# A change to a kernel

A Trainium2 kernel in raw Bass. Each change is traced through the code before it is run; then its result is given, and at the end why.

## The inputs

From the reference program:

~~~python
D_MODEL = 1024
BATCH = 1
SEQ = 512
DEPTH = 1
DEC_BATCH = 8
DEC_SEQ = 1
PAST_LEN = 4096
PAGE_SIZE = 128
SSM_GROUP_CH = 16
SSM_GROUPS = 24
SSM_DIM = SSM_GROUPS * SSM_GROUP_CH
SSM_STATE = 64
N_HEADS = 8
HEAD_DIM = 64
KV_HEADS = 2
ATTN_DIM = N_HEADS * HEAD_DIM
KV_DIM = KV_HEADS * HEAD_DIM
CMP_BLOCK = 32
CMP_HIDDEN = 64
SEL_BLOCK = 64
N_SELECT = 8
WINDOW = 512
QUERY_BLOCK = 128
FORCE_BONUS = 1e4
CONV_DIM = 384
CONV_WIDTH = 3
N_EXPERT_GROUPS = 4
EXPERTS_PER_GROUP = 4
N_EXPERTS = N_EXPERT_GROUPS * EXPERTS_PER_GROUP
TOP_K = 2
D_FF_EXPERT = 256
RMS_EPS = 1e-6
N_IN = SSM_DIM + ATTN_DIM + 6 * KV_DIM + 3 * N_HEADS + 3 * CONV_DIM + 3 * D_MODEL
kernel_name = "hybrid_s5_nsa_shortconv_hiermoe_step"
~~~

The reference program's inputs, by name, type and shape:

~~~text
x_prompt: float32 [1, 512, 1024]
x_sample: float32 [8, 1, 1024]
cache_kv: float32 [1, 320, 128, 4, 2, 64]
page_table: int32 [8, 32]
cache_win: float32 [1, 8, 512, 2, 2, 64]
state_ssm: float32 [1, 8, 24, 64, 2]
state_conv: float32 [1, 8, 2, 384]
norm_attn_g: float32 [1, 1024]
w_in: float32 [1, 1024, 5912]
ssm_a_re: float32 [1, 24, 64]
ssm_a_im: float32 [1, 24, 64]
ssm_log_dt: float32 [1, 24]
ssm_b_re: float32 [1, 24, 64, 16]
ssm_b_im: float32 [1, 24, 64, 16]
ssm_c_re: float32 [1, 24, 16, 64]
ssm_c_im: float32 [1, 24, 16, 64]
ssm_d: float32 [1, 384]
ssm_w_glu: float32 [1, 384, 384]
ssm_b_glu: float32 [1, 384]
cmp_pe: float32 [1, 2, 32, 64]
cmp_w1: float32 [1, 2, 2048, 64]
cmp_w2: float32 [1, 2, 64, 64]
conv_w: float32 [1, 3, 384]
w_br_ssm: float32 [1, 384, 1024]
w_br_attn: float32 [1, 512, 1024]
w_br_conv: float32 [1, 384, 1024]
w_out: float32 [1, 1024, 1024]
norm_ffn_g: float32 [1, 1024]
w_router_group: float32 [1, 1024, 4]
b_router_group: float32 [1, 4]
w_router_expert: float32 [1, 1024, 16]
b_router_expert: float32 [1, 16]
moe_w_gate: float32 [1, 16, 1024, 256]
moe_w_up: float32 [1, 16, 1024, 256]
moe_w_down: float32 [1, 16, 256, 1024]
norm_final_g: float32 [1024]
~~~

## The kernel

This version passes the check below. Parts that the changes do not touch are left out, as marked.

~~~python
from contextlib import ExitStack
import numpy as np
import concourse.bass as bass
from concourse import mybir
from concourse.alu_op_type import AluOpType as ALU
F32 = mybir.dt.float32
F32R = mybir.dt.float32r
I32 = mybir.dt.int32
U32 = mybir.dt.uint32
ACT = mybir.ActivationFunctionType
AX_X = mybir.AxisListType.X
P = 128
D = 1024
KD = D // P
SEQ = 512
NB = 8
T = SEQ + NB
HALF = T // 2
PAST = 4096
PAGE = 128
PAGES = PAST // PAGE
HD = 64
HEADS = 8
KVH = 2
GRP = HEADS // KVH
CB = 32
NCB = PAST // CB
SELB = 64
WINDOW = 512
SLOTS = 8
SG = 24
SC = 16
ST = SG * SC // P
SN = SG * 64 // P
N_EXP = 16
FF = 256
EPS = 1e-6
TURN = 4096
SIN_SCALE = 6.2831850
HUGE = 1e30
N_POOL = 320
N_STORED = 3
BRANCH_K = (3, 3, 4)
Z_U, Z_Q, Z_KV, Z_CB, Z_CC, Z_CX = 0, 3, 7, 13, 16, 19
NZ = 22
CHUNKS = ((0, HALF), (HALF, T))
def cody_waite(x, bits):
    parts = []
    for _ in range(2):
        m, e = np.frexp(x)
        part = float(np.ldexp(np.round(m * 2.0**bits), e - bits))
        parts.append(part)
        x = x - part
    return parts + [float(x)]
class Chain:
    def __init__(self, engine, sem):
        self.engine, self.sem, self.n = engine, sem, 0
    def __call__(self, ins):
        self.n += 1
        ins.then_inc(self.sem, 1)
        self.engine.wait_ge(self.sem, self.n)
def constants():
# ... lines 63 to 76 left out
    return {
# ... lines 78 to 89 left out
        "iota": np.tile(np.arange(PAGES), (P, 1)),
        "group": np.stack([g, g == 0, g == 1], 1),
        "npos": np.tile(-at, (P, 1)),
        "rank": np.tile([4.0, 3.0, 2.0, 1.0], (P, 1)),
# ... lines 94 to 100 left out
def pack():
    at, n, rows_ = {}, 0, {}
    for name, v in constants().items():
        v = v.reshape(v.shape[0], -1).astype(np.float32)
        at[name], rows_[name] = (n, n + v.shape[1]), v
        n += v.shape[1]
    out = np.zeros((P, n), np.float32)
    for name, (a, b) in at.items():
        out[0:rows_[name].shape[0], a:b] = rows_[name]
    return at, n, out
CST, CST_N, CST_ARRAY = pack()
def build(nc, io):
    ctx = ExitStack()
    with ctx:
        mixers = ExitStack()
        def sb(name, shape, dt=F32, stack=ctx):
            return stack.enter_context(nc.sbuf_tensor(name, shape, dt))
        def sem(name):
            return ctx.enter_context(nc.semaphore(name))
        bank = [ctx.enter_context(nc.psum_tensor(f"bank{i}", [P, 512], F32)) for i in range(8)]
        H = sb("H", [P, KD, T], stack=mixers)
        Z = sb("Z", [P, NZ, T], stack=mixers)
        W_RING = sb("W_RING", [P, 2, KD, P], stack=mixers)
        CMP = sb("CMP", [P, 2, PAGES * 256], stack=mixers)
        X = CMP[:, 1, 0:KD * T].rearrange("p (k t) -> p k t", k=KD)
        WORK = sb("WORK", [P, 12, 512], stack=mixers)
        TWICE = sb("TWICE", [P, 3200], stack=mixers)
        tvec = TWICE[:, 0:SEQ]
        w_glu = TWICE[:, 512:1664].rearrange("p (k n) -> p k n", k=ST)
        BT = TWICE[:, 1664:2432].rearrange("p (c r n) -> p c r n", c=ST, r=2)
        CT = TWICE[:, 2432:3200].rearrange("p (i r n) -> p i r n", i=SN, r=2)
        VC = TWICE[:, 0:1024].rearrange("p (b n) -> p b n", b=NB)
        CB2 = TWICE[:, 1024:2064].rearrange("p (e t) -> p e t", e=2)
        QN = TWICE[0:NB, 2064:2576]
        sm = TWICE[:, 2576:3088]
        AUX = sb("AUX", [P, 4 * T], stack=mixers)
        mixers.close()
        HL = sb("HL", [P, KD, T], F32R)
        GL1 = sb("GL1", [P, 2, KD, FF], F32R)
        sb("gap_z0", [P, 8 * T - 4096])
        AL = [sb(f"AL{j}", [P, 2, T], F32R) for j in range(2)]
# ... lines 142 to 146 left out
        WL = [sb(f"WL{j}", [P, 2, D], F32R) for j in range(2)]
# ... lines 148 to 151 left out
        HH = sb("HH", [P, KD, T], F32R)
# ... lines 153 to 161 left out
        GL, AH = [GL0, GL1], [AH0, AH1]
        GH = [[GH0[:, 0], GH0[:, 1]], [GH1_GATE[:], GH1_UP[:]]]
        WH = [[WH0[:, 0], WH0[:, 1]], [WH1_0[:], WH1_1[:]]]
        def wide(x):
            return x.bitcast(F32)
# ... lines 167 to 211 left out
        WF = WORK[:, :, :].rearrange("p a b -> p (a b)")
        ZF = Z[:, :, :].rearrange("p a b -> p (a b)")
        def cc(name, rows=P):
            a, b = CST[name]
            return cst[0:rows, a:b]
        identity = cc("ident")
        KCT = ZF[:, 20 * T:20 * T + 1024].rearrange("p (b n) -> p b n", b=NB)
        XPT = W_RING[:, :, :, :].rearrange("p w k n -> p w (k n)")
        tmpx = XPT[:, 0].rearrange("p (k s n) -> p k s n", k=2, s=2)
        XP = XPT[:, 1].rearrange("p (k g r b) -> p k g r b", k=2, g=2, r=16)
        VN = WF[:, 0:1024].rearrange("p (b k n) -> p b k n", b=2, k=4)
        Sb = [WF[:, 1024 + 512 * j:1536 + 512 * j] for j in range(2)]
        Ex = [WF[:, 2048 + 512 * j:2560 + 512 * j] for j in range(2)]
        PT = [WF[:, 3072 + 512 * j:3584 + 512 * j] for j in range(2)]
        SCc, PTC, VB, YN = (WF[:, 4096 + 512 * j:4608 + 512 * j] for j in range(4))
        M = WF[:, 0:KD * T].rearrange("p (n t) -> p n t", n=KD)
        KG, VG = (CMP[:, 0, 4096 * j:4096 * (j + 1)] for j in range(2))
        KW, VW = (CMP[:, 1, 4096 * j:4096 * (j + 1)] for j in range(2))
        KVT = [[KG, VG], [KW, VW]]
        LATE = WF[:, KD * T:]
        QR = LATE[:, 0:256].rearrange("p (m d) -> p m d", m=GRP)
        SE = LATE[:, 256:768].rearrange("p (b m n) -> p b m n", b=2, m=GRP)
        O2 = LATE[:, 768:1280].rearrange("p (b m d) -> p b m d", b=2, m=GRP)
        KN = LATE[0:NB, 1280:1792].rearrange("p (s n) -> p s n", s=4)
        rt = LATE[0:104, 0:240].rearrange("p (a j k) -> p a j k", a=12, j=5)
        comb = LATE[0:104, 240:320].rearrange("p (j e) -> p j e", j=5)
        lg = LATE[0:104, 320:420].rearrange("p (j e) -> p j e", j=5)
        stT = TWICE[0:2 * GRP, 1024:1280].rearrange("p (a n) -> p a n", a=2)
        cu = rstd[:]
        HID = W_RING[:, 0, 0:4, :].rearrange("p (b k) n -> p b (k n)", b=2)
        combT = ZF[0:N_EXP, 12 * T:13 * T]
        WB = ZF[:, 20 * T:20 * T + 1024].rearrange("p (s k n) -> p s k n", s=2, k=4)
        SG = AUX[:, 0:2 * T].rearrange("p (s t) -> p s t", s=2)
        BB = AUX[:, 2 * T:4 * T].rearrange("p (s t) -> p s t", s=2)
        GU = [r.rearrange("p (w k f) -> p w k f", w=2, k=KD) for r in (CMP[:, 0, 0:4096], ZF[:, 0:4096])]
        WD = [CMP[:, 0, 4096 + 2048 * j:6144 + 2048 * j].rearrange("p (f n) -> p f n", f=2) for j in range(2)]
        A = [ZF[:, (8 + 2 * j) * T:(10 + 2 * j) * T].rearrange("p (f t) -> p f t", f=2) for j in range(2)]
        PROD = ZF[:, 3 * T:3 * T + 4096]
# ... lines 250 to 312 left out
        x_again, mo_done, mo_ready, win_stored = sem("x_again"), sem("mo_done"), sem("mo_ready"), sem("win_stored")
        lg_done, rx_ready, re_ready, comb_ready, ct_done, ct_ready, comb_stored = (
            sem(n) for n in ("lg_done", "rx_ready", "re_ready", "comb_ready", "ct_done", "ct_ready", "comb_stored"))
        gu_in, wd_in, cb_in = ([sem(f"{n}{j}") for j in range(2)] for n in ("gu_in", "wd_in", "cb_in"))
        gu_done, silu_ready, up_ready, a_ready, dn_done, dn_ready = (
            sem(n) for n in ("gu_done", "silu_ready", "up_ready", "a_ready", "dn_done", "dn_ready"))
        hh_ready, hl_ready, gh_ready, gl_ready, wh_ready, wl_ready, ah_ready, al_ready = (
            sem(n) for n in ("hh_ready", "hl_ready", "gh_ready", "gl_ready", "wh_ready", "wl_ready", "ah_ready",
# ... lines 321 to 333 left out
        def par(k, i=None):
            return spar[:, k, :] if i is None else spar[:, k, i:i + 1]
        beside = [[t for t in (3 + 2 * i, 4 + 2 * i) if t < NZ] for i in range(SN)]
        N_UNITS = 64
        def unit(n):
            return n // 16, n // 8 % 2, n % 8, (n // 16 + 1) * P
        block = ctx.enter_context(nc.Block())
        def load_pages(engine, s, b, first, groups, arrived, later):
            with engine.Fori(0, groups) as i:
                at = [engine.value_load(ptab[0:1, bass.ds(s * PAGES + first + 8 * i + 2 * j, 1)], min_val=0,
                                        max_val=N_POOL - 1) for j in range(4)]
                if later:
                    engine.wait_ge(hid_done, s)
                for j in range(4):
                    engine.dma_start(CMP[:, b, bass.ds((first + 8 * i + 2 * j) * 256, 256)],
                                     io["cmp"][bass.ds(at[j], 1)].rearrange("o p n -> p (o n)")).then_inc(arrived, 16)
        @block.sync
        def _(sp):
# ... lines 352 to 359 left out
            for t in range(NZ):
# ... lines 361 to 368 left out
                if t == 1:
# ... lines 370 to 379 left out
                    sp.dma_start(pt8[:], io["pt8"]).then_inc(cst_in, 16)
            with sp.Fori(1, 4) as i:
                for b in range(2):
                    load_pages(sp, 2 * i + b, b, 0, PAGES // 8, pages_in[b], True)
# ... lines 384 to 390 left out
            def new_row(sem_, dst, s, pos):
                for g in range(KVH):
                    sp.dma_start(dst[SLOTS * g + SLOTS - 1::16, pos * HD:pos * HD + HD],
                                 KN[:, s, g * HD:g * HD + HD]).then_inc(sem_, 16)
# ... lines 395 to 399 left out
            sp.wait_ge(qs_done, 1)
            def merge_loads(br, first):
                nk = BRANCH_K[br]
                with sp.Fori(first, 4) as i:
                    for b in range(2):
                        q = 8 * br + 2 * i + b
                        if br or first:
                            sp.wait_ge(mz_done, q - 1)
                            sp.wait_ge(mb_done, q - 1)
                        sp.dma_start(W_RING[:, b], io["w_m"][bass.ds(q, 1)].rearrange("o p k n -> p (o k) n"))\
                            .then_inc(w_in[b], 16)
                        sp.dma_start(WB[:, b, 0:nk], io[f"w_b{br}"][bass.ds(2 * i + b, 1)]
                                     .rearrange("o p k n -> p (o k) n")).then_inc(wb_in[b], 16)
# ... lines 413 to 431 left out
            for b in range(2):
                sp.wait_ge(mz_done, 23 + b)
                sp.dma_start(W_RING[:, b], io["w_o"][b]).then_inc(w_in[b], 16)
            with sp.Fori(1, 4) as i:
                for b in range(2):
                    sp.wait_ge(mo_done, 2 * i)
# ... lines 438 to 441 left out
            sp.dma_start(WD[1], io["w_d"][1]).then_inc(wd_in[1], 16)
            sp.wait_ge(ct_ready, 2)
            sp.dma_start(io["comb"], combT).then_inc(comb_stored, 16)
            sp.wait_ge(comb_stored, 16)
            def comb_load(b, e):
                sp.dma_start(CB2[:, b, :], io["comb"][bass.ds(e, 1), :].to_broadcast([P, T])).then_inc(cb_in[b], 16)
            comb_load(0, 0)
            comb_load(1, 1)
            with sp.Fori(1, N_EXP // 2) as i:
                for b in range(2):
                    e = 2 * i + b
# ... lines 453 to 465 left out
        def _(pool):
# ... lines 467 to 505 left out
            pool.dma_start(io["o_hlast"], hlast[:]).then_inc(stored, 16)
            with pool.Fori(1, 4) as i:
                for b in range(2):
                    load_pages(pool, 2 * i + b, b, 1, PAGES // 8, odd_pages_in[b], True)
# ... lines 510 to 518 left out
            for br in range(3):
                with pool.Fori(0, 4) as i:
                    for b in range(2):
                        q = 8 * br + 2 * i + b
                        pool.wait_ge(mb_ready, q + 2)
                        out = M[:, bass.ds(2 * i + b, 1), :].rearrange("p o t -> p (o t)")
                        if br == 0:
                            pool.tensor_tensor(out, SG[:, b], BB[:, b], ALU.mult).then_inc(mm_ready, 1)
                        else:
                            pool.tensor_tensor(SG[:, b], SG[:, b], BB[:, b], ALU.mult).then_inc(pool_step, 1)
                            pool.wait_ge(pool_step, step.n + 8 * (br - 1) + 2 * i + b + 1)
                            pool.tensor_tensor(out, out, SG[:, b], ALU.add).then_inc(mm_ready, 1)
            pool.wait_ge(lg_done, 1)
            for k in range(KD):
                pool.wait_ge(hh_ready, k + 1)
                pool.tensor_tensor(HL[:, k, :], H[:, k, :], wide(HH[:, k, :]), ALU.subtract).then_inc(hl_ready, 1)
            with pool.Fori(0, N_EXP // 2) as i:
                for b in range(2):
                    e = 2 * i + b
# ... lines 538 to 549 left out
        def rms_scalar(act, n, src):
            for k in range(KD):
                act.activation(H[:, k, :], src(k), ACT.Square).then_inc(sq_ready, 1)
            act.wait_ge(ms_ready, n + 1)
            for c, (a, b) in enumerate(CHUNKS):
                act.activation(rstd[:, a:b], bank[c][:, 0:HALF], ACT.Sqrt, bias=epsb[:],
                               scale=1.0 / D).then_inc(rms_ready, 1)
        def rms_tensor(pe, n):
            for k in range(KD):
                pe.wait_ge(sq_ready, KD * n + k + 1)
                for c, (a, b) in enumerate(CHUNKS):
                    mm = pe.matmul(bank[c][:, 0:HALF], ones[:], H[:, k, a:b], start=(k == 0), stop=(k == KD - 1))
            mm.then_inc(ms_ready, 1)
        def rms_vector(dve, step, n, src, dst):
            dve.wait_ge(rms_ready, 2 * (n + 1))
            step(dve.reciprocal(rstd[:], rstd[:]))
            for k in range(KD):
                dve.scalar_tensor_tensor(dst(k), src(k), gains[:, n, k:k + 1], rstd[:], ALU.mult,
                                         ALU.mult).then_inc(norm_ready, 1)
        @block.scalar
        def _(act):
# ... lines 571 to 573 left out
            def z_copy(t):
                act.wait_ge(z_done, t + 1)
                for c, (a, b) in enumerate(CHUNKS):
                    mm = act.activation(Z[:, t, a:b], bank[2 * (t % 2) + c][:, 0:HALF], ACT.Copy,
                                        scale=HD**-0.5 if Z_Q <= t < Z_KV else 1.0)
                mm.then_inc(z_ready, 1)
            def sincos(u, a, s, c, n):
                act.wait_ge(ang_ready, n)
                act.activation(s, u, ACT.Sin, scale=SIN_SCALE).then_inc(trig_ready, 1)
                act.activation(c, a, ACT.Sin, scale=-SIN_SCALE, bias=halfpi[:]).then_inc(trig_ready, 1)
# ... lines 584 to 634 left out
            def pt_copy(n):
                L = unit(n)[3]
                act.wait_ge(t_done, n + 1)
                if n >= 2:
                    act.wait_ge(pv_done, n - 1)
                act.activation(PT[n % 2][:, 0:L], bank[2 + n % 2][:, 0:L], ACT.Copy).then_inc(pt_ready, 1)
            def yt_copy(qt):
                act.wait_ge(yt_done, qt + 1)
                act.activation(Z[:, Z_CC:Z_CC + GRP, qt * P:(qt + 1) * P],
                               bank[7][:, :].rearrange("p (m q) -> p m q", m=GRP), ACT.Copy).then_inc(yt_ready, 1)
            def hid_gelu(smp):
                act.wait_ge(hid_done, smp + 2)
                act.wait_ge(kc_done, smp + 1)
                act.activation(HID[:, smp % 2, :], bank[7][:, 0:2 * NCB], ACT.Gelu_apprx_tanh, bias=cbias[:])\
                    .then_inc(hid_ready, 1)
            def kc_copy(smp):
                act.wait_ge(kc_done, smp + 2)
                act.activation(KCT[:, smp, :], bank[7][:, 2 * NCB:3 * NCB], ACT.Copy).then_inc(kc_ready, 1)
                act.activation(VC[:, smp, :], bank[7][:, 3 * NCB:4 * NCB], ACT.Copy).then_inc(kc_ready, 1)
            for n in range(N_UNITS):
                qt, br, pos, L = unit(n)
                at = n % 16
                act.wait_ge(sb_ready, n + 1)
                if n >= 2:
                    act.wait_ge(t_done, n - 1)
                act.activation(Ex[n % 2][:, 0:L], Sb[n % 2][:, 0:L], ACT.Exp, bias=nmax[:, n:n + 1],
                               accum_out=lsum[:, n:n + 1]).then_inc(e_ready, 1)
                if n >= 1:
                    pt_copy(n - 1)
                if at == 0 and qt:
                    hid_gelu(2 * qt - 1)
                if at == 1 and qt:
                    kc_copy(2 * qt - 1)
                if at == 3 and qt:
                    yt_copy(qt - 1)
                if at == 9:
                    hid_gelu(2 * qt)
                if at == 10:
                    kc_copy(2 * qt)
            pt_copy(N_UNITS - 1)
            hid_gelu(NB - 1)
            kc_copy(NB - 1)
            yt_copy(3)
            act.wait_ge(ss_ready, 1)
            act.activation(sm[0:64, 64:192], sm[0:64, 64:192], ACT.Exp, bias=small[0:64, 0:1],
                           accum_out=small[0:64, 1:2]).then_inc(es_ready, 1)
            act.sem_inc(mz_ready, 1)
            act.sem_inc(mb_ready, 1)
            def merge_copies(br):
                with act.Fori(0, 4) as i:
                    for b in range(2):
                        q = 8 * br + 2 * i + b
                        act.wait_ge(mz_done, q + 1)
                        act.wait_ge(mm_ready, q + 1)
                        for c, (lo, hi_) in enumerate(CHUNKS):
                            mm = act.activation(SG[:, b, lo:hi_], bank[c][:, 0:HALF], ACT.Sigmoid)
                        mm.then_inc(mz_ready, 1)
                        act.wait_ge(mb_done, q + 1)
                        for c, (lo, hi_) in enumerate(CHUNKS):
                            mm = act.activation(BB[:, b, lo:hi_], bank[2 + c][:, 0:HALF], ACT.Copy)
                        mm.then_inc(mb_ready, 1)
            def chunk_exp(n):
                act.wait_ge(se_ready, n + 1)
                act.activation(SE[:, 1 - n].rearrange("p m n -> p (m n)"), SE[:, 1 - n].rearrange("p m n -> p (m n)"),
                               ACT.Exp).then_inc(ex_ready, 1)
            merge_copies(0)
            chunk_exp(0)
            merge_copies(1)
            chunk_exp(1)
            act.wait_ge(w8_ready, 1)
            act.activation(stT[:, 0, :], stT[:, 0, :], ACT.Exp).then_inc(ew_ready, 1)
            merge_copies(2)
            def gu_high(b, uses):
                act.wait_ge(gu_in[b], 16 * uses)
                for w in range(2):
                    act.activation(GH[b][w], GU[b][:, w], ACT.Copy).then_inc(gh_ready, 1)
            act.wait_ge(mm_ready, 26)
            gu_high(0, 1)
            act.wait_ge(mo_ready, KD + 2)
            act.wait_ge(mz_done, 24)
            rms_scalar(act, 1, lambda k: X[:, k, :])
            for k in range(KD):
                act.wait_ge(norm_ready, KD + k + 1)
                act.activation(HH[:, k, :], H[:, k, :], ACT.Copy).then_inc(hh_ready, 1)
            act.wait_ge(rx_ready, 1)
            act.activation(rt[:, 0], rt[:, 0], ACT.Exp).then_inc(re_ready, 1)
            act.wait_ge(rx_ready, 2)
            act.activation(rt[:, 1], rt[:, 1], ACT.Exp).then_inc(re_ready, 1)
            def silu(e, b, f):
                act.wait_ge(gu_done, 2 * e + f + 1)
                if f == 0:
                    act.wait_ge(dn_ready, 8 * e + 1)
                for c, (lo, hi_) in enumerate(CHUNKS):
                    mm = act.activation(A[b][:, f, lo:hi_], bank[4 * ((b + f) % 2) + c][:, 0:HALF], ACT.Silu)
                mm.then_inc(silu_ready, 1)
            def down_high(e, b, uses):
                act.wait_ge(wd_in[b], 16 * uses)
                for f in range(2):
                    act.activation(WH[b][f], WD[b][:, f, :], ACT.Copy).then_inc(wh_ready, 1)
                for f in range(2):
                    act.wait_ge(a_ready, 2 * e + f + 1)
                    act.activation(AH[b][:, f, :], A[b][:, f, :], ACT.Copy).then_inc(ah_ready, 1)
            with act.Fori(0, N_EXP // 2 - 1) as i:
                for b in range(2):
                    silu(2 * i + b, b, 0)
                    gu_high(1 - b, i + 1 + b)
                    silu(2 * i + b, b, 1)
                    down_high(2 * i + b, b, i + 1)
            silu(N_EXP - 2, 0, 0)
            gu_high(1, N_EXP // 2)
            silu(N_EXP - 2, 0, 1)
            down_high(N_EXP - 2, 0, N_EXP // 2)
            silu(N_EXP - 1, 1, 0)
            silu(N_EXP - 1, 1, 1)
            down_high(N_EXP - 1, 1, N_EXP // 2)
            act.wait_ge(dn_ready, 8 * N_EXP + 9)
            rms_scalar(act, 2, lambda k: X[:, k, :])
        @block.vector
        def _(dve):
# ... lines 754 to 776 left out
            def angle(i):
                if i >= 1:
                    dve.wait_ge(trig_ready, 4 + 2 * i)
                step(dve.tensor_scalar(kint, tvec, par(MH, i), None, ALU.mult))
                step(dve.scalar_tensor_tensor(kf, tvec, par(MH, i), kint, ALU.mult, ALU.subtract))
                step(dve.scalar_tensor_tensor(uu, tvec, par(RR, i), kf, ALU.mult, ALU.add))
                step(dve.tensor_scalar(kint, uu, 1.0, None, ALU.mult))
                step(dve.tensor_tensor(uu, uu, kint, ALU.subtract))
                step(dve.scalar_tensor_tensor(au, uu, -1.0, uu, ALU.mult, ALU.max))
                dve.sem_inc(ang_ready, 1)
# ... lines 787 to 806 left out
            for i in range(SN):
# ... lines 808 to 816 left out
                R, I = bank[4][:, :], bank[5][:, :]
# ... lines 818 to 845 left out
            def row(k):
                return spar[:, k, :].unsqueeze(2).broadcast_to([P, SN, NB])
            def madd(dst, terms):
                t0, t1 = stmp[:, 0], stmp[:, 1]
                for n, (k, x, sub) in enumerate(terms):
                    step(dve.tensor_tensor(t0 if n == 0 else t1, x, row(k), ALU.mult))
                    if n:
                        last = n == len(terms) - 1
                        step(dve.tensor_tensor(dst if last else t0, t0, t1, ALU.subtract if sub else ALU.add))
            madd(hlast[:, :, 0, 1:], [(ABR, h0[:, :, 0], 0), (ABI, h0[:, :, 1], 1),
                                      (CR, RIs[:, :, 0], 0), (CI, RIs[:, :, 1], 1)])
# ... lines 857 to 878 left out
            for g in range(KVH):
                def of_g(x):
                    return x.rearrange("p (a g c) -> p a g c", g=KVH, c=16)[:, :, g, :]
                step(dve.tensor_tensor(of_g(SCc), bank[6 if g == 0 else 1][:, 0:256]
                                       .rearrange("p (a c) -> p a c", c=16), of_g(cc("bias_p")), ALU.add))
            step(dve.tensor_reduce(cmax[:], sc3, AX_X, ALU.max))
# ... lines 885 to 894 left out
            def combine(qt):
# ... lines 896 to 908 left out
                def weighted(out, o, b):
                    step(dve.tensor_tensor(out.rearrange("p (h d) -> p h d", d=HD),
                                           o.rearrange("p (h d) -> p h d", d=HD),
                                           wts[:, b].unsqueeze(2).broadcast_to([P, HEADS, HD]), ALU.mult))
                dve.wait_ge(oc_done, qt + 1)
                if qt:
                    dve.wait_ge(yt_done, qt)
                else:
                    dve.wait_ge(ptc_done, 1)
                weighted(YN, bank[6][:, :], 0)
# ... lines 919 to 999 left out
            for n, br in enumerate((1, 0)):
                if br:
                    dve.wait_ge(kn_in_w, 64)
                    dve.wait_ge(qs_done, 1)
                else:
                    dve.wait_ge(kn_in, 64)
                K, V = (x.rearrange("p (n d) -> p n d", d=HD) for x in KVT[br])
                for m in range(GRP):
                    step(dve.tensor_tensor(P3, K, QR[:, m].unsqueeze(1).broadcast_to([P, SELB, HD]), ALU.mult))
                    step(dve.tensor_reduce(SE[:, br, m, :], P3, AX_X, ALU.add))
                    step(dve.scalar_tensor_tensor(SE[:, br, m, :], cc("dist_w") if br else dsel, -2.0**-(m + 1),
                                                  SE[:, br, m, :], ALU.mult, ALU.add))
                step(dve.tensor_reduce(stat[:, 0, GRP * br:GRP * br + GRP], SE[:, br], AX_X, ALU.max))
# ... lines 1013 to 1024 left out
            def per_group(x):
                return x.unsqueeze(2).broadcast_to([8, 16, SLOTS])
            step(dve.tensor_reduce(stW[:, 0], by_group[0], AX_X, ALU.max))
            step(dve.tensor_tensor(by_group[0], by_group[0], per_group(stW[:, 0]), ALU.subtract))
            dve.sem_inc(w8_ready, 1)
            dve.wait_ge(ew_ready, 1)
            step(dve.tensor_tensor(stT[:, 1], stT[:, 1], stT[:, 0], ALU.mult))
            step(dve.tensor_reduce(stW[:, 1], by_group[1], AX_X, ALU.add))
            step(dve.tensor_scalar(stW[:, 1], stW[:, 1], 1.0, None, ALU.max))
            step(dve.reciprocal(stW[:, 2], stW[:, 1]))
            step(dve.tensor_tensor(by_group[0], by_group[0], per_group(stW[:, 2]), ALU.mult))
            dve.sem_inc(wn_ready, 1)
            dve.wait_ge(wn_done, 1)
            step(dve.tensor_copy(wn[:], bank[6][:, 256:264]))
            o2v = O2.rearrange("p b m d -> p (b m) d")
            step(dve.tensor_tensor(o2v, o2v, wn[:].unsqueeze(2).broadcast_to([P, 8, HD]), ALU.mult))
            dve.sem_inc(o2_scaled, 1)
            dve.wait_ge(ot_done, 1)
            for g in range(KVH):
                r = slice(g * HD, g * HD + HD)
                step(dve.tensor_tensor(ya[r, 0], bank[5][r, P:P + 64].rearrange("p (b h) -> p h b", h=HEADS)
                                       [:, GRP * g:GRP * g + GRP, :], gbc[r, 0], ALU.mult))
            step(dve.tensor_tensor(ya[:, 1:3].rearrange("p a m b -> p (a m b)"), bank[7][:, 64:128],
                                   gbc[:, 1:3].rearrange("p a m b -> p (a m b)"), ALU.mult))
            step(dve.tensor_tensor(ya[:, 0], ya[:, 0], ya[:, 1], ALU.add))
            step(dve.tensor_tensor(Z[:, Z_CC:Z_CC + GRP, SEQ:T], ya[:, 0], ya[:, 2], ALU.add))
            dve.sem_inc(ya_ready, 1)
            dve.sem_inc(mo_ready, 2)
            dve.wait_ge(x_again, 48)
            with dve.Fori(0, 4) as i:
                for b in range(2):
                    dve.wait_ge(mo_done, 2 * i + b + 1)
                    for c, (lo, hi_) in enumerate(CHUNKS):
                        x = X[:, bass.ds(2 * i + b, 1), lo:hi_].rearrange("p o t -> p (o t)")
                        mm = dve.tensor_tensor(x, x, bank[2 * b + c][:, 0:HALF], ALU.add)
                    mm.then_inc(mo_ready, 1)
            def gu_low(e, b):
                for w in range(2):
                    dve.wait_ge(gh_ready, 2 * e + w + 1)
                    dve.tensor_tensor(GL[b][:, w], GU[b][:, w], wide(GH[b][w]), ALU.subtract).then_inc(gl_ready, 1)
            gu_low(0, 0)
            dve.wait_ge(mo_ready, KD + 2)
            dve.wait_ge(ms_ready, 2)
            rms_vector(dve, step, 1, lambda k: X[:, k, :], lambda k: H[:, k, :])
            dve.wait_ge(lg_done, 1)
            step(dve.tensor_copy(lg, bank[4][0:104, 0:100].rearrange("p (j e) -> p j e", j=5)))
            s5 = [small[0:104, 192 + 5 * j:197 + 5 * j] for j in range(12)]
            def over4(x):
                return x.unsqueeze(2).broadcast_to([104, 5, 4])
            def first_max(x, top, oh):
                step(dve.tensor_reduce(top, x, AX_X, ALU.max))
                step(dve.tensor_tensor(oh, x, over4(top), ALU.is_equal))
                step(dve.tensor_tensor(oh, oh, cc("rank", 104).unsqueeze(1).broadcast_to([104, 5, 4]), ALU.mult))
                step(dve.tensor_reduce(s5[11], oh, AX_X, ALU.max))
                step(dve.tensor_tensor(oh, oh, over4(s5[11]), ALU.is_equal))
            e_g, e_4, oh_g, oh_1, oh_2, le4, c4 = (rt[:, j] for j in range(7))
            t16 = rt[:, 8:12].rearrange("p a j k -> p (a j k)").rearrange("p (j g k) -> p j g k", j=5, g=4)
            c16 = comb.rearrange("p j (g k) -> p j g k", g=4)
            l16 = lg[:, :, 4:20].rearrange("p j (g k) -> p j g k", g=4)
            first_max(lg[:, :, 0:4], s5[0], oh_g)
            step(dve.tensor_tensor(e_g, lg[:, :, 0:4], over4(s5[0]), ALU.subtract))
            dve.sem_inc(rx_ready, 1)
            for j in range(5):
                step(dve.tensor_tensor(t16[:, j], l16[:, j], oh_g[:, j].unsqueeze(2).broadcast_to([104, 4, 4]),
                                       ALU.mult))
            for j in range(5):
                step(dve.tensor_reduce(le4[:, j], t16[:, j].rearrange("p g k -> p k g"), AX_X, ALU.add))
            step(dve.tensor_reduce(s5[1], le4, AX_X, ALU.max))
            step(dve.tensor_tensor(e_4, le4, over4(s5[1]), ALU.subtract))
            dve.sem_inc(rx_ready, 1)
            dve.wait_ge(re_ready, 1)
            step(dve.tensor_reduce(s5[2], e_g, AX_X, ALU.add))
            step(dve.reciprocal(s5[2], s5[2]))
            dve.wait_ge(re_ready, 2)
            first_max(e_4, s5[3], oh_1)
            step(dve.scalar_tensor_tensor(e_4, oh_1, -2.0, e_4, ALU.mult, ALU.add))
            first_max(e_4, s5[4], oh_2)
            step(dve.tensor_tensor(s5[5], s5[3], s5[4], ALU.add))
            step(dve.reciprocal(s5[5], s5[5]))
            step(dve.tensor_tensor(s5[5], s5[5], s5[2], ALU.mult))
            step(dve.tensor_tensor(s5[3], s5[3], s5[5], ALU.mult))
            step(dve.tensor_tensor(s5[4], s5[4], s5[5], ALU.mult))
            step(dve.tensor_tensor(oh_1, oh_1, over4(s5[3]), ALU.mult))
            step(dve.tensor_tensor(oh_2, oh_2, over4(s5[4]), ALU.mult))
            step(dve.tensor_tensor(c4, oh_1, oh_2, ALU.add))
            for j in range(5):
                step(dve.tensor_tensor(c16[:, j], oh_g[:, j].unsqueeze(2).broadcast_to([104, 4, 4]),
                                       c4[:, j].unsqueeze(1).broadcast_to([104, 4, 4]), ALU.mult))
            dve.sem_inc(comb_ready, 1)
            dve.wait_ge(ct_done, 1)
            step(dve.tensor_copy(combT[:, 0:416], bank[5][0:N_EXP, 0:416]))
            dve.sem_inc(ct_ready, 1)
            step(dve.tensor_copy(combT[:, 416:T], bank[6][0:N_EXP, 0:104]))
            dve.sem_inc(ct_ready, 1)
            dve.sem_inc(dn_ready, KD + 1)
            def up_mul(e, b, last=False):
                for f in range(2):
                    dve.wait_ge(silu_ready, 2 * e + f + 1)
                    for c, (lo, hi_) in enumerate(CHUNKS):
                        a = A[b][:, f, lo:hi_]
                        mm = dve.tensor_tensor(a, a, bank[4 * ((b + f) % 2) + 2 + c][:, 0:HALF], ALU.mult)
                    mm.then_inc(up_ready, 1)
                    if f == 0 and not last:
                        gu_low(e + 1, 1 - b)
            def add_down(e, b):
                with dve.Fori(0, 4) as n:
                    for j in range(2):
                        dve.wait_ge(dn_done, 8 * e + 2 * n + j + 1)
                        for c, (lo, hi_) in enumerate(CHUNKS):
                            x = X[:, bass.ds(2 * n + j, 1), lo:hi_].rearrange("p o t -> p (o t)")
                            mm = dve.tensor_tensor(x, x, bank[4 * (1 - b) + 2 * j + c][:, 0:HALF], ALU.add)
                        mm.then_inc(dn_ready, 1)
            up_mul(0, 0)
            with dve.Fori(0, N_EXP // 2 - 1) as i:
                for b in range(2):
                    up_mul(2 * i + 1 + b, 1 - b)
                    add_down(2 * i + b, b)
            up_mul(N_EXP - 1, 1, last=True)
            add_down(N_EXP - 2, 0)
            add_down(N_EXP - 1, 1)
            dve.wait_ge(dn_ready, 8 * N_EXP + 9)
            dve.wait_ge(ms_ready, 3)
            rms_vector(dve, step, 2, lambda k: X[:, k, :], lambda k: H[:, k, :])
        @block.tensor
        def _(pe):
            pe.wait_ge(dve_const, 1)
            rms_tensor(pe, 0)
            def z_tile(t):
                if t == 0:
                    pe.wait_ge(rms_ready, 2)
                pe.wait_ge(w_in[t % 2], 16 * (t // 2 + 1))
                if t >= 2:
                    pe.wait_ge(z_ready, t - 1)
                for k in range(KD):
                    if t == 0:
                        pe.wait_ge(norm_ready, k + 1)
                    for c, (a, b) in enumerate(CHUNKS):
# ... lines 1162 to 1164 left out
            def bu(i):
                if i >= 1:
                    pe.wait_ge(v_done, i)
                    pe.wait_ge(ris_ready, i)
                r = slice(32 * (i % 4), 32 * (i % 4) + 32)
                for part in range(2):
                    w = BT[r, i // 4, part, :]
                    pe.matmul(bank[4 + part][:, :], w, Z[r, i // 4, 0:SEQ], start=True, stop=True,
                              tile_position=(32 * (i % 4), 0))
                    mm = pe.matmul(bank[7][:, NB * part:NB * part + NB], w, Z[r, i // 4, SEQ:T], start=True,
                                   stop=True, tile_position=(32 * (i % 4), 0))
                mm.then_inc(bu_ready, 1)
            def y(i):
                r = slice(32 * (i % 4), 32 * (i % 4) + 32)
                pe.wait_ge(h_ready, i + 1)
                if i >= 4:
                    pe.wait_ge(skip_ready, i // 4)
                pe.matmul(bank[6][r, :], CT[:, i, 0, :], hr, start=True, stop=False, tile_position=(0, r.start))
                pe.matmul(bank[6][r, :], CT[:, i, 1, :], hi, start=False, stop=True,
                          tile_position=(0, r.start)).then_inc(y_done, 1)
# ... lines 1185 to 1229 left out
            def hidden(out, rhs):
                for v in range(2):
                    for r in range(16):
                        mm = pe.matmul(out[v * HD:v * HD + HD], w1[:, v, r, :], rhs(v, r), start=(r == 0),
                                       stop=(r == 15), tile_position=(0, v * HD))
                mm.then_inc(hid_done, 1)
            def second(hid, n, kc, vc):
                for g in range(KVH):
                    pe.matmul(vc[0:n, g * HD:g * HD + HD], hid[:, g * n:g * n + n], w2[:, 1, :], start=True, stop=True)
                for g in range(KVH):
                    mm = pe.matmul(kc[g * HD:g * HD + HD, 0:n], w2[:, 0, :], hid[:, g * n:g * n + n], start=True,
                                   stop=True, tile_position=(0, g * HD))
                mm.then_inc(kc_done, 1)
# ... lines 1243 to 1249 left out
            for b in range(2):
                for kt in range(4):
                    mm = pe.transpose(bank[4 + b][:, kt * P:(kt + 1) * P], Z[:, Z_KV + 3 + 2 * b, kt * P:(kt + 1) * P],
                                      identity)
                mm.then_inc(vt_done, 1)
            for qt in range(4):
                mm = pe.transpose(bank[7][:, 24 * qt:24 * qt + 24], Gt[:, qt * P:(qt + 1) * P], identity[0:24, 0:24])
            mm.then_inc(gt_done, 1)
            for qt in range(4):
                for pos in range(HEADS):
                    m, g = divmod(pos, 2)
                    r = slice(g * HD, g * HD + HD)
                    at = (qt * GRP + m) * 16
                    mm = pe.matmul(bank[6 if g == 0 else 1][:, at:at + 16], Z[r, Z_Q + m, qt * P:(qt + 1) * P], kcp[r, :], start=True,
                                   stop=True, tile_position=(g * HD, 0))
            mm.then_inc(sc_done, 1)
            def scores(n):
                qt, br, pos, L = unit(n)
                m, g = divmod(pos, 2)
                r = slice(g * HD, g * HD + HD)
                if n >= 2:
                    pe.wait_ge(sb_ready, n - 1)
                pe.matmul(bank[n % 2][:, 0:L], Z[r, Z_Q + m, qt * P:(qt + 1) * P], Z[r, Z_KV + 2 + 2 * br, 0:L],
                          start=True, stop=True, tile_position=(g * HD, 0)).then_inc(s_done, 1)
            def turn(n):
                L = unit(n)[3]
                pe.wait_ge(e_ready, n + 1)
                if n >= 2:
                    pe.wait_ge(pt_ready, n - 1)
                for k in range(L // P):
                    mm = pe.transpose(bank[2 + n % 2][:, k * P:(k + 1) * P], Ex[n % 2][:, k * P:(k + 1) * P], identity)
                mm.then_inc(t_done, 1)
            def pv(n):
                qt, br, pos, L = unit(n)
                g = pos % 2
                pe.wait_ge(pt_ready, n + 1)
                if n == 0:
                    pe.wait_ge(vt_ready, 2)
                if n % 16 == 0 and qt:
                    pe.wait_ge(y_nat, qt)
                for k in range(L // P):
                    mm = pe.matmul(bank[4 + br][:, pos * HD:pos * HD + HD], PT[n % 2][:, k * P:(k + 1) * P],
                                   VN[:, br, k, g * HD:g * HD + HD], start=(k == 0), stop=(k == L // P - 1))
                mm.then_inc(pv_done, 1)
            def out_c(qt):
                if qt:
                    pe.wait_ge(y_nat, qt)
                pe.matmul(bank[6][:, :], PTC[:, qt * P:(qt + 1) * P], VB, start=True, stop=True).then_inc(oc_done, 1)
            def y_turn(qt):
                pe.wait_ge(y_nat, qt + 1)
                pe.wait_ge(kc_ready, 2 + 4 * (qt + 1))
                for m in range(GRP):
                    mm = pe.transpose(bank[7][:, m * P:(m + 1) * P], YN[:, m * P:(m + 1) * P], identity)
                mm.then_inc(yt_done, 1)
            pe.wait_ge(kc_ready, 2)
# ... lines 1305 to 1307 left out
            for qt in range(4):
                mm = pe.transpose(bank[7][:, qt * P:(qt + 1) * P], SCc[:, qt * P:(qt + 1) * P], identity)
            mm.then_inc(ptc_done, 1)
            pe.wait_ge(ptc_ready, 1)
# ... lines 1312 to 1328 left out
            def second_layer(smp):
                pe.wait_ge(hid_ready, smp + 2)
                second(HID[:, smp % 2], NCB, bank[7][:, 2 * NCB:3 * NCB], bank[7][:, 3 * NCB:4 * NCB])
# ... lines 1332 to 1353 left out
            for m in range(GRP):
                mm = pe.transpose(bank[6][0:NB, m * P:(m + 1) * P], Z[:, Z_Q + m, SEQ:T], identity)
            mm.then_inc(qn_done, 1)
            pe.wait_ge(yt_ready, 4)
            for j in range(4):
                mm = pe.transpose(bank[7][0:NB, j * P:(j + 1) * P], Z[:, Z_KV + 2 + j, SEQ:T], identity)
            mm.then_inc(kn_done, 1)
            pe.wait_ge(qn_ready, 1)
# ... lines 1362 to 1373 left out
            pe.wait_ge(qs_copied, 1)
            pe.transpose(bank[4][0:64, 0:P], sm[:, 0:64], identity).then_inc(st_done, 1)
            pe.wait_ge(p_ready, 1)
            pe.transpose(bank[4][:, 0:64], sm[0:64, 64:192], identity[0:64, 0:64])
            pe.matmul(bank[5][0:16, 0:P], cc("sum_g", 64), sm[0:64, 64:192], start=True, stop=True)\
                .then_inc(imp_done, 1)
# ... lines 1380 to 1387 left out
            def merge(br, y0):
                nk = BRANCH_K[br]
                with pe.Fori(0, 4) as i:
                    for b in range(2):
                        q = 8 * br + 2 * i + b
# ... lines 1393 to 1404 left out
                                               start=(k == 0), stop=(k == nk - 1))
                        mm.then_inc(mb_done, 1)
            merge(0, Z_U)
            merge(1, Z_CB)
            pe.wait_ge(o2_ready, 2)
            for a in range(2):
                mm = pe.transpose(bank[6][0:8, a * P:(a + 1) * P], stat[:, a, :], identity)
            mm.then_inc(stt_done, 1)
            pe.wait_ge(wn_ready, 1)
            pe.transpose(bank[6][:, 256:264], stT[:, 0, :], identity[0:8, 0:8]).then_inc(wn_done, 1)
            pe.wait_ge(o2_scaled, 1)
            for br in range(2):
                for m in range(GRP):
                    for g in range(KVH):
                        at = 64 + (GRP * br + m) * NB
                        mm = pe.matmul(bank[7][g * HD:g * HD + HD, at:at + NB], O2[:, br, m, :],
                                       cc("sel_g").rearrange("p (g b) -> p g b", g=KVH)[:, g, :], start=True, stop=True,
                                       tile_position=(0, g * HD))
            mm.then_inc(ot_done, 1)
            pe.wait_ge(ya_ready, 1)
            merge(2, Z_CC)
            pe.wait_ge(mm_ready, 26)
            pe.wait_ge(mb_ready, 25)
            with pe.Fori(0, 4) as i:
                for b in range(2):
                    pe.wait_ge(w_in[b], 16 * (NZ // 2 + 12 + i + 1))
                    pe.wait_ge(mo_ready, 2 * i + b + 1)
                    for k in range(KD):
                        for c, (lo, hi_) in enumerate(CHUNKS):
                            mm = pe.matmul(bank[2 * b + c][:, 0:HALF], W_RING[:, b, k, :], M[:, k, lo:hi_],
                                           start=(k == 0), stop=(k == KD - 1))
                    mm.then_inc(mo_done, 1)
            pe.wait_ge(mo_ready, KD + 2)
            rms_tensor(pe, 1)
            pe.wait_ge(x_again, 48)
            pe.wait_ge(norm_ready, 2 * KD)
            for j in range(5):
                out = bank[4][0:104, 20 * j:20 * j + 20]
                pe.matmul(out, ones[0:1, 0:104], rb[:], start=True, stop=False)
                for k in range(KD):
                    mm = pe.matmul(out, H[:, k, 104 * j:104 * j + 104], rw[:, k, :], start=False, stop=(k == KD - 1))
            mm.then_inc(lg_done, 1)
            pe.wait_ge(comb_ready, 1)
            for j in range(5):
                out = bank[5][0:N_EXP, 104 * j:104 * j + 104] if j < 4 else bank[6][0:N_EXP, 0:104]
                mm = pe.transpose(out, comb[:, j, :], identity[0:104, 0:104])
            mm.then_inc(ct_done, 1)
            pe.wait_ge(ct_ready, 2)
            def gate_up(e, b):
                pe.wait_ge(gl_ready, 2 * e + 2)
                for f in range(2):
                    if f == 1:
                        pe.wait_ge(dn_ready, 8 * e + 1)
                    elif not (isinstance(e, int) and e == 0):
                        pe.wait_ge(up_ready, 2 * e)
                    for w in range(2):
                        for k in range(KD):
                            if isinstance(e, int) and e == f == w == 0:
                                pe.wait_ge(hl_ready, k + 1)
                            high, low = (x[:, k, f * P:(f + 1) * P] for x in (GH[b][w], GL[b][:, w]))
                            for j, (wt, h) in enumerate(((high, HH), (high, HL), (low, HH))):
                                for c, (lo, hi_) in enumerate(CHUNKS):
                                    mm = pe.matmul(bank[4 * ((b + f) % 2) + 2 * w + c][:, 0:HALF], wt,
                                                   h[:, k, lo:hi_], start=(k == j == 0),
                                                   stop=(k == KD - 1 and j == 2))
                    mm.then_inc(gu_done, 1)
            def down(e, b):
                pe.wait_ge(wl_ready, 2 * e + 2)
                pe.wait_ge(al_ready, 2 * e + 2)
                for n in range(KD):
                    if n >= 2:
                        pe.wait_ge(dn_ready, 8 * e + n - 1 + 9)
                    for f in range(2):
                        high, low = (x[:, n * P:(n + 1) * P] for x in (WH[b][f], WL[b][:, f]))
                        for j, (wt, a) in enumerate(((high, AH[b]), (high, AL[b]), (low, AH[b]))):
                            for c, (lo, hi_) in enumerate(CHUNKS):
                                mm = pe.matmul(bank[4 * (1 - b) + 2 * (n % 2) + c][:, 0:HALF], wt,
                                               a[:, f, lo:hi_], start=(f == j == 0), stop=(f == 1 and j == 2))
                    mm.then_inc(dn_done, 1)
            gate_up(0, 0)
            with pe.Fori(0, N_EXP // 2 - 1) as i:
                gate_up(2 * i + 1, 1)
                pe.wait_ge(up_ready, 4 * i + 3)
                down(2 * i, 0)
                gate_up(2 * i + 2, 0)
                pe.wait_ge(up_ready, 4 * i + 5)
                down(2 * i + 1, 1)
            gate_up(N_EXP - 1, 1)
            pe.wait_ge(up_ready, 2 * N_EXP - 1)
            down(N_EXP - 2, 0)
            pe.wait_ge(up_ready, 2 * N_EXP)
            down(N_EXP - 1, 1)
            rms_tensor(pe, 2)
def tiles(w):
    k, n = w.shape
    return w.reshape(k // P, P, n // P, P).transpose(2, 1, 0, 3)
def rows(v):
    return np.moveaxis(v.reshape(*v.shape[:-1], v.shape[-1] // P, P), -1, 0)
def lay_out(i):
    x = np.concatenate([i["x_prompt"][0], i["x_sample"][:, 0]])
    w = i["w_in"][0]
    qcols = [384 + h * HD + d for j in range(GRP) for h in (j, j + GRP) for d in range(HD)]
    cols = np.concatenate([np.arange(0, 384), qcols, np.arange(896, 1664), np.arange(1688, 2840)])
    BT = np.zeros((ST, 4, 2, SC, 2, 2, 64), np.float32)
    CT = np.zeros((SN, 2, 64, 2, 2, SC), np.float32)
    for part, (b, c) in enumerate((("ssm_b_re", "ssm_c_re"), ("ssm_b_im", "ssm_c_im"))):
        b, c = i[b][0].reshape(ST, 4, 2, 64, SC), i[c][0].reshape(SN, 2, SC, 64)
        for g in range(2):
            BT[:, :, g, :, part, g, :] = b[:, :, g].transpose(0, 1, 3, 2)
            CT[:, g, :, part, g, :] = c[:, g].transpose(0, 2, 1)
    def state(v):
        return v.reshape(SN, 2, 64).transpose(1, 2, 0).reshape(P, SN)
    ldt = np.repeat(i["ssm_log_dt"][0], 64)
    return {
        "xT": x.T.reshape(KD, P, T).transpose(1, 0, 2),
        "gains": rows(np.stack([i["norm_attn_g"][0], i["norm_ffn_g"][0], i["norm_final_g"]])),
        "w_z": tiles(w[:, cols]),
        "w_gates": w[:, 1664:1688].reshape(KD, P, 24).transpose(1, 0, 2),
        "prm": np.stack([state(i["ssm_a_re"][0]), state(i["ssm_a_im"][0]), state(ldt)], 1),
        "BT": BT.transpose(1, 2, 3, 0, 4, 5, 6).reshape(P, ST, 2, P),
        "CT": CT.transpose(1, 2, 0, 3, 4, 5).reshape(P, SN, 2, 32),
        "h0": i["state_ssm"][0].reshape(NB, SN, 2, 64, 2).transpose(2, 3, 1, 4, 0).reshape(P, SN, 2, NB),
        "sdb": rows(np.stack([i["ssm_d"][0], i["ssm_b_glu"][0]])),
# ... lines 1528 to 1549 left out
        "b_r": np.concatenate([i["b_router_group"][0], i["b_router_expert"][0]])[None],
        "w_gu": np.stack([i["moe_w_gate"][0], i["moe_w_up"][0]], 1).reshape(N_EXP, 2, KD, P, FF)
        .transpose(0, 3, 1, 2, 4),
        "w_d": i["moe_w_down"][0].reshape(N_EXP, 2, P, D).transpose(0, 2, 1, 3),
        "cprev": i["state_conv"][0].reshape(NB, 2, ST, P).transpose(3, 2, 1, 0),
    }
OUTS = {
# ... lines 1557 to 1562 left out
def give_back(r):
    kv = r["o_kvT"].reshape(6, KVH, HD, T)
    hl = r["o_hlast"].reshape(2, 64, SN, 2, NB + 1).transpose(4, 2, 0, 1, 3).reshape(NB + 1, SG, 64, 2)
    cl = r["o_clast"].transpose(3, 2, 1, 0).reshape(NB + 1, 2, SG * SC)
    kv_rows = kv[:4].transpose(3, 0, 1, 2)
    y = r["o_yT"].transpose(2, 1, 0).reshape(T, D)
    win_p = kv[4:].transpose(3, 0, 1, 2)
    win_s = r["o_win"].reshape(2, NB, KVH, WINDOW, HD).transpose(1, 3, 0, 2, 4)
    return tuple(np.ascontiguousarray(a) for a in (
        y[None, :SEQ], y[SEQ:, None], kv_rows[None, None, :SEQ], kv_rows[None, SEQ:, None], win_p[None, None, :SEQ],
        win_s[None], hl[None, :1], hl[None, 1:], cl[None, :1], cl[None, 1:]))
def kernel(**inputs):
    import concourse.bacc as bacc
    from concourse.bass_utils import run_bass_kernel_spmd
    arrays = {k: np.ascontiguousarray(v) for k, v in lay_out({k: np.asarray(v) for k, v in inputs.items()}).items()}
    nc = bacc.Bacc("TRN2", target_bir_lowering=False, num_devices=1)
    io = {k: nc.dram_tensor("in_" + k, v.shape, mybir.dt.from_np(v.dtype), kind="ExternalInput").ap()
          for k, v in arrays.items()}
    io |= {k: nc.dram_tensor(k, s, F32, kind="ExternalOutput").ap() for k, s in OUTS.items()}
    io["comb"] = nc.dram_tensor("comb", (N_EXP, T), F32, kind="Internal").ap()
    build(nc, io)
    r = run_bass_kernel_spmd(nc, [{"in_" + k: v for k, v in arrays.items()}], core_ids=[0]).results[0]
    return give_back(r)
~~~

## The check

Each version is built for the chip and then run in the instruction-level simulator with its race detector on. The run must end, and the outputs must be finite and agree with the reference within bounds. A version can fail by a data race, a semaphore race, a deadlock, NaN or inf, wrong values, a read of memory that it has not written, or a refusal by the build. The simulator fills memory that was never written with NaN and refuses most reads of bytes that still belong to an earlier tile. The race detector takes semaphore waits and drains, with what follows from them, as order. Queue order serves between TensorE's matmuls and transposes, except in the row-tile case below; on another engine it does not order a compute instruction's write after an earlier compute instruction's read, whatever the distance. It also counts as data races, when nothing orders them, two engines on one PSUM bank and 32-partition quadrant, reads included; two matmuls from different row tiles of one tiling mode into one bank and quadrant; and two Pool instructions in which different Q7 cores both read or both write the same 16 partitions, the cores being counted from each operand's start partition. A wait on an engine's compute instruction covers its earlier compute instructions. Most reads of SBUF or PSUM bytes last written under another tensor's name are refused, padding included.

## Change 1, to the kernel above

~~~diff
--- before.py
+++ after.py
@@ -680,8 +680,8 @@
                            accum_out=small[0:64, 1:2]).then_inc(es_ready, 1)
             act.sem_inc(mz_ready, 1)
             act.sem_inc(mb_ready, 1)
-            def merge_copies(br):
-                with act.Fori(0, 4) as i:
+            def merge_copies(br, first=0, last=4):
+                with act.Fori(first, last) as i:
                     for b in range(2):
                         q = 8 * br + 2 * i + b
                         act.wait_ge(mz_done, q + 1)
@@ -697,10 +697,12 @@
                 act.wait_ge(se_ready, n + 1)
                 act.activation(SE[:, 1 - n].rearrange("p m n -> p (m n)"), SE[:, 1 - n].rearrange("p m n -> p (m n)"),
                                ACT.Exp).then_inc(ex_ready, 1)
-            merge_copies(0)
+            merge_copies(0, 0, 2)
             chunk_exp(0)
-            merge_copies(1)
+            merge_copies(0, 2, 4)
+            merge_copies(1, 0, 2)
             chunk_exp(1)
+            merge_copies(1, 2, 4)
             act.wait_ge(w8_ready, 1)
             act.activation(stT[:, 0, :], stT[:, 0, :], ACT.Exp).then_inc(ew_ready, 1)
             merge_copies(2)
@@ -1068,6 +1070,7 @@
             rms_vector(dve, step, 1, lambda k: X[:, k, :], lambda k: H[:, k, :])
             dve.wait_ge(lg_done, 1)
             step(dve.tensor_copy(lg, bank[4][0:104, 0:100].rearrange("p (j e) -> p j e", j=5)))
+            dve.sem_inc(dn_ready, KD + 1)
             s5 = [small[0:104, 192 + 5 * j:197 + 5 * j] for j in range(12)]
             def over4(x):
                 return x.unsqueeze(2).broadcast_to([104, 5, 4])
@@ -1112,11 +1115,10 @@
                                        c4[:, j].unsqueeze(1).broadcast_to([104, 4, 4]), ALU.mult))
             dve.sem_inc(comb_ready, 1)
             dve.wait_ge(ct_done, 1)
-            step(dve.tensor_copy(combT[:, 0:416], bank[5][0:N_EXP, 0:416]))
+            step(dve.tensor_copy(combT[:, 0:416], bank[0][0:N_EXP, 0:416]))
             dve.sem_inc(ct_ready, 1)
-            step(dve.tensor_copy(combT[:, 416:T], bank[6][0:N_EXP, 0:104]))
+            step(dve.tensor_copy(combT[:, 416:T], bank[1][0:N_EXP, 0:104]))
             dve.sem_inc(ct_ready, 1)
-            dve.sem_inc(dn_ready, KD + 1)
             def up_mul(e, b, last=False):
                 for f in range(2):
                     dve.wait_ge(silu_ready, 2 * e + f + 1)
@@ -1444,12 +1446,6 @@
                 for k in range(KD):
                     mm = pe.matmul(out, H[:, k, 104 * j:104 * j + 104], rw[:, k, :], start=False, stop=(k == KD - 1))
             mm.then_inc(lg_done, 1)
-            pe.wait_ge(comb_ready, 1)
-            for j in range(5):
-                out = bank[5][0:N_EXP, 104 * j:104 * j + 104] if j < 4 else bank[6][0:N_EXP, 0:104]
-                mm = pe.transpose(out, comb[:, j, :], identity[0:104, 0:104])
-            mm.then_inc(ct_done, 1)
-            pe.wait_ge(ct_ready, 2)
             def gate_up(e, b):
                 pe.wait_ge(gl_ready, 2 * e + 2)
                 for f in range(2):
@@ -1482,6 +1478,12 @@
                                                a[:, f, lo:hi_], start=(f == j == 0), stop=(f == 1 and j == 2))
                     mm.then_inc(dn_done, 1)
             gate_up(0, 0)
+            pe.wait_ge(silu_ready, 1)
+            pe.wait_ge(comb_ready, 1)
+            for j in range(5):
+                out = bank[0][0:N_EXP, 104 * j:104 * j + 104] if j < 4 else bank[1][0:N_EXP, 0:104]
+                mm = pe.transpose(out, comb[:, j, :], identity[0:104, 0:104])
+            mm.then_inc(ct_done, 1)
             with pe.Fori(0, N_EXP // 2 - 1) as i:
                 gate_up(2 * i + 1, 1)
                 pe.wait_ge(up_ready, 4 * i + 3)
~~~

### Trace

1. Hunks in order.
 - `merge_copies(br, first=0, last=4)`: the ACT loop bounds become arguments; it touches SG, BB, banks 0 to 3, `mz_*`, `mb_*`, `mm_ready`.
 - ACT calls: `chunk_exp(0)` and `chunk_exp(1)` move into the middle of branches 0 and 1; they touch SE, `se_ready`, `ex_ready`.
 - DVE: `dve.sem_inc(dn_ready, KD + 1)` moves to just after the `lg` copy out of bank 4.
 - DVE: `combT` is now copied from banks 0 and 1 instead of 5 and 6.
 - PE: the comb transposes and their waits leave the place before `gate_up`; the wait on `ct_ready` goes.
 - PE: after `gate_up(0, 0)`, waits on `silu_ready` 1 and `comb_ready` 1, then transposes into banks 0 and 1 and `ct_done`.

2. Loop split. For br=0 the calls cover i=0,1 (q=0..3) and i=2,3 (q=4..7); for br=1, q=8..11 and q=12..15. Since `q = 8 * br + 2 * i + b` is absolute, every threshold is as before: q=0 waits `mz_done` 1, q=4 waits 5, q=15 waits 16. No trip is lost or repeated. The sets of SG and BB still alternate by b.

3. Does ACT now block on `se_ready` 1 while something needed for it sits behind q=4? `chunk_exp(0)` needs the DVE pass n=0, br=1, which waits `kn_in_w` 64 and `qs_done` 1, then works on KW, QR, P3 and SE. P3's storage PROD is `ZF[:, 3 * T:3 * T + 4096]`, below tile 11, whereas merge inputs are Z_U (tiles 0 to 2) and Z_CB (13 to 15). No merge output feeds those operations. `kn_in_w` comes from SP's `new_row`, defined before `sp.wait_ge(qs_done, 1)` and before `merge_loads`; the calls themselves are in left-out lines (395 to 399 or 413 to 431).

4. Same question for `chunk_exp(1)`, now after q=11. It needs DVE n=1, hence `ex_ready` from `chunk_exp(0)`, already issued by ACT, and `kn_in` 64. SP's `merge_loads(1, 0)` ends with waits of 14 on `mz_done` and `mb_done`. PE could reach 14 only with ACT's q=12 or so, behind `chunk_exp(1)`. A `kn_in` row issued after that loop would form a cycle; issued before it, SP needs at most `mz_done` 6, which the first half of branch 1 has already passed. Which holds is in left-out SP lines. The printed lines show no cycle; this stays a residual risk.

5. Are the SE accesses still ordered? DVE writes SE, raises `se_ready`, ACT waits n+1 and then raises `ex_ready`. The handshake does not involve the merge count, so moving it leaves it intact. SG and BB in AUX do not overlap LATE.

6. MoE entry on PE. After `lg_done` PE runs `gate_up(0, 0)`. f=0 writes banks 0 to 3 (`4 * ((b + f) % 2) + 2 * w + c`). Who last touched them? Banks 0 and 1: ACT's Sqrt in `rms_scalar`, whose `rms_ready` DVE waits for before the `norm_ready` that PE awaits at `2 * KD`. Banks 2 and 3: DVE's residual adds, covered by `mo_ready` KD+2. Both closed without the removed `ct_ready` wait.

7. f=1 writes banks 4 to 7. Bank 4 holds logits until DVE's copy. PE waits `dn_ready` 8·0+1 = 1; the 9 is added after `step(...)` has waited for that copy. Banks 5 and 6 are no longer used for comb. No reader of 4 to 7 remains at that point.

8. Does the early 9 open another wait too soon? `silu(0, 0, 0)` needs 1 and also `gu_done` 1. `gate_up(1, 1)` f=1 needs 9 and writes banks 0 to 3, but its f=0 part first waits `up_ready` 2. `up_mul(0, 0)` follows both combT copies in DVE order and each is waited by `step`, so `up_ready` 2 proves the reads of banks 0 and 1 over. Later `dn_ready` values come from `add_down`, also DVE, after the inc. The first 10 arises only after `dn_done` 1.

9. Transposes into banks 0 and 1. The previous content is the gate half for f=0, read by ACT `silu(0, 0, 0)` for c=0,1, with `silu_ready` on the last. PE waits 1, which covers both reads. Afterwards ACT `silu(0, 0, 1)` reads banks 4 and 5: other banks. DVE `up_mul` f=0 reads banks 2 and 3, which the transposes do not write. Widths: j=0..3 end at column 416, j=4 takes 104 in bank 1; both fit 512. The Trainium skill's PSUM page says a first matmul clears bits over its bank and the quadrants written, not data; both groups in banks 0 and 1 are already finished, so nothing is lost. The operands are the former fp32 ones, and the output is PSUM, legal for PE.

10. Row tiles: K=104 and the preceding K=128 matmuls both start at partition 0 and span the full array height, so queue order between TensorE writes serves. The DVE read of partitions 0 to 15 waits `ct_done`, set on the bank 1 transpose; the skill's TensorE page has matmuls complete in program order, so bank 0 is covered.

11. Deadlock at the entry? PE needs `gl_ready` 2 (DVE `gu_low(0, 0)`, before the norm), `hl_ready` 1..8 (Pool, after `lg_done`), `dn_ready` 1 (DVE, before the router). ACT reaches silu after `rx_ready` 2, given by DVE without PE. PE's `comb_ready` needs `re_ready` 2 from ACT, issued before silu. DVE's `ct_done` then follows. `up_mul(0, 0)` comes next, then `gate_up(1, 1)` via `gl_ready` 4. No cycle. SP still waits `ct_ready` 2 for storing combT.

12. What else ran only after `ct_ready` and now runs beside the router? ACT writes A[0] (`ZF` 8T to 10T), GH[1] by `gu_high(1, 1)`, then WH[0]; PE reads HH, HL, GH[0], GL[0]. Router data include rt, comb, lg in `LATE[0:104, 0:420]` and combT at `ZF` 12T. A[0] is disjoint from both. HL lies over H, but Pool writes it after `lg_done`, and the router no longer reads H.

13. Do GH1_GATE, GH1_UP or WH0 lie over rt, comb or lg? Their allocations are in left-out lines 142 to 161. If one did, ACT's write would be unordered with DVE's router operations and PE's read of comb. HH itself must avoid rt, because both are live already. Nothing printed shows an overlap.

14. Weighing. Two residual risks rest on unseen lines: the storage of GH1 under the router (a race) and the place of `kn_in` in SP's stream (a deadlock). All printed orderings close. The riskiest new access is PE's write of bank 0 after `gate_up(0, 0)`, closed by `pe.wait_ge(silu_ready, 1)` in front and `up_ready` 2 behind. The forecast is that the version passes.

Verdict before the run: it passes the check (chance of passing: 68 in 100).

### Result

The version passed the check.

## Why change 1 passed

A near version deadlocked:

~~~text
DeadlockException: Deadlock detected!
simulate(): machine quiescent with 43 timeline(s) still parked — deadlock:
  core 0 I-1067: parked on SemWait { wait: SyncWait { sync_type: semaphore, id: 214, ant_name: Some("ct_ready"), wait_mode: sem_ge_imm, wait_value: Some(2), wait_reg: None }, receive_overhead_ns: 0 }
  core 0 I-2762: parked on SemWait { wait: SyncWait { sync_type: semaphore, id: 227, ant_name: Some("dn_ready"), wait_mode: sem_ge_reg, wait_value: None, wait_reg: Some("Activation_tmp_2759") }, receive_overhead_ns: 8 }
[cut]
~~~

From that version to this one:

~~~diff
--- before.py
+++ after.py
@@ -1071,4 +1071,5 @@
             dve.wait_ge(lg_done, 1)
             step(dve.tensor_copy(lg, bank[4][0:104, 0:100].rearrange("p (j e) -> p j e", j=5)))
+            dve.sem_inc(dn_ready, KD + 1)
             s5 = [small[0:104, 192 + 5 * j:197 + 5 * j] for j in range(12)]
             def over4(x):
@@ -1119,5 +1120,4 @@
             step(dve.tensor_copy(combT[:, 416:T], bank[1][0:N_EXP, 0:104]))
             dve.sem_inc(ct_ready, 1)
-            dve.sem_inc(dn_ready, KD + 1)
             def up_mul(e, b, last=False):
                 for f in range(2):
~~~

The likeliest break was the position of the `KD + 1` increment. PE now runs `gate_up(0, 0)` before the comb transposes. Its f=1 half waits `dn_ready` 1, and so does `silu(0, 0, 0)` on ACT. The transposes in turn wait `silu_ready` 1.

In this version `dve.sem_inc(dn_ready, KD + 1)` follows the `lg` copy. It needs only `lg_done` and the completion wait inside `step`. It therefore opens both waits before the router, and after the last read of bank 4, which f=1 overwrites.

In the near version the increment stood after the second `ct_ready`, so DVE first needed `ct_done`. PE could not give that: f=1 waited for `dn_ready` 1. The printed message agrees: I-2762 is parked on `dn_ready` through `Activation_tmp_2759`, which is likely the wait in `silu`, and I-1067 on `ct_ready` 2, likely SP's wait before storing `combT`. The PE and DVE entries are not in the printed part; the code gives them. The rule is the code's own circular wait.

Bank reuse also holds. `pe.wait_ge(silu_ready, 1)` covers ACT's reads of banks 0 and 1. `gate_up(1, 1)` writes banks 0 to 3 only after `up_ready` 2, which DVE reaches after both `combT` copies.

The trace in hindsight. Steps 7 and 11 decided it: `dn_ready` 1 comes from DVE before the router and after the bank 4 read, so the circular wait is absent. Step 11 gave this in a clause, without testing the later position that the near version had. Steps 8 and 9 closed the bank hazards with the right lines.

Step 4 rested on left-out SP lines and step 13 on left-out allocations. Step 3 also took P3's storage to be PROD, which no printed line states. The pass settles steps 4 and 13 for the simulator: no cycle through `kn_in`, and no race detected between the early expert work and the router tiles. Neither is shown for the chip (not run).

To carry over. When work is moved ahead of a handshake on one engine, check that the increments its waits need do not sit behind that handshake on another engine, and that an increment moved earlier still follows the last read it releases.
